# A change to a kernel

A Trainium2 kernel in Tile. Each change is traced through the code before it is run; then its result is given, and at the end why.

## The inputs

From the reference program:

~~~python
D_MODEL = 1024
BATCH = 1
SEQ = 512
DEPTH = 2
DEC_BATCH = 8
DEC_SEQ = 8
PAST_LEN = 256
PAGE_SIZE = 128
PLE_DIM = 256
D_FF = 4 * D_MODEL
RMS_EPS = 1e-6
ROPE_THETA = 10000.0
N_HEADS = 16
HEAD_DIM = D_MODEL // N_HEADS
KV_HEADS = 4
Q_PER_KV = N_HEADS // KV_HEADS
Q_DIM = N_HEADS * HEAD_DIM
KV_DIM = KV_HEADS * HEAD_DIM
N_BRANCH = 3
CMP_BLOCK = 32
CMP_HIDDEN = 4 * HEAD_DIM
SEL_BLOCK = 64
CMP_PER_SEL = SEL_BLOCK // CMP_BLOCK
TOP_N = 16
WINDOW = 512
Q_BLOCK = 128
NSA_IN = Q_DIM + 6 * KV_DIM + N_BRANCH * N_HEADS
FORCED_CUR = 3e4
FORCED_FIRST = 2e4
HG_EXPAND = 128
HG_HEADS = D_MODEL // HG_EXPAND
HG_DK = HG_EXPAND
HG_DV = D_MODEL // HG_HEADS
HG_CHUNK = 64
HG_IN = 4 * D_MODEL
N_ATTN_LAYERS = (DEPTH + 1) // 2
N_REC_LAYERS = DEPTH // 2
kernel_name = 'nsa_hgrn2_hybrid_step'
_first_inputs = setup_inputs
_narrow_inputs = setup_inputs
~~~

The reference program's inputs, by name, type and shape:

~~~text
x_prompt: float32 [1, 512, 1024]
x_sample: float32 [8, 8, 1024]
cache_nsa_kv: float32 [1, 20, 128, 4, 4, 64]
state_nsa_win: float32 [1, 8, 256, 2, 4, 64]
state_hgrn: float32 [1, 8, 8, 128, 128]
page_table: int32 [8, 2]
p_prompt: float32 [2, 1, 512, 256]
p_sample: float32 [2, 8, 8, 256]
norm_mix: float32 [2, 1024]
norm_mlp: float32 [2, 1024]
norm_ple: float32 [2, 1024]
norm_final: float32 [1024]
nsa_w_in: float32 [1, 1024, 2608]
nsa_cmp_pe: float32 [1, 2, 32, 64]
nsa_cmp_w1: float32 [1, 2, 32, 64, 256]
nsa_cmp_w2: float32 [1, 2, 256, 64]
nsa_w_out: float32 [1, 1024, 1024]
hg_w_in: float32 [1, 1024, 4096]
hg_lb_logits: float32 [1, 1024]
hg_norm: float32 [1, 128]
hg_w_out: float32 [1, 1024, 1024]
mlp_w1: float32 [2, 1024, 4096]
mlp_w2: float32 [2, 4096, 1024]
ple_w_proj: float32 [2, 256, 1024]
ple_w_gate: float32 [2, 1024, 1024]
~~~

## The kernel

This version passes the check below. Parts that the changes do not touch are left out, as marked.

~~~python
from contextlib import ExitStack
import numpy as np
import concourse.bass as bass
import concourse.tile as tile
from concourse import mybir
F32 = mybir.dt.float32
F32R = mybir.dt.float32r
BF = mybir.dt.bfloat16
I32 = mybir.dt.int32
AF = mybir.ActivationFunctionType
OP = mybir.AluOpType
AX = mybir.AxisListType
PSUM = bass.MemoryType.PSUM
DRAM = bass.MemoryType.DRAM
TP, DB, DT = 512, 8, 8
NT = TP + DB * DT
H2 = NT // 2
D, KT = 1024, 8
NH, HD, KVH, PER = 16, 64, 4, 4
# ... lines 20 to 23 left out
MCOL = 280
CD_BUFS, PH_BUFS, WCOL = 2, 3, 1072
RATE0, RATE = 0.5, (1, 0.6, 0.8, 2.5)
HFILL0, HFILL = 4, 1.5
NQD = 1
Q3B = 1
VAT, PM6, PM7 = (1, 3, 5), 6, 8
LAG = 2
ON_POOL = (0, 0, 0, 0, 1, 0)
# ... lines 33 to 38 stand in the diff
DU = 0
MAGIC = 0x5F3759DF
def pack(w):
    k, m = w.shape
    return np.ascontiguousarray(w.reshape(k // 128, 128, m // 128, 128).transpose(2, 1, 0, 3))
def shape_constants():
    f32 = np.float32
    half = HD // 2
    inv = (f32(10000.0) ** (-np.arange(half, dtype=f32) / f32(half))).astype(f32)
    pos = np.concatenate([np.arange(TP), np.tile(PAST + np.arange(DT), DB)]).astype(f32)
# ... lines 49 to 53 left out
    cols = {}
    cols["ident"] = np.eye(128, dtype=f32)
    cols["causal"] = np.where(p[None, :] > p[:, None], f32(NEG), f32(0))
    t = np.arange(TP).reshape(4, 128)
    n = np.arange(16)
    vis = (32 * (n[None, None, :] + 1) - 1) <= t[:, :, None]
    cols["cadd"] = np.where(vis, f32(0), f32(NEG)).transpose(1, 0, 2).reshape(128, 64)
    cols["cmul"] = vis.astype(f32).transpose(1, 0, 2).reshape(128, 64)
    cols["hmask"] = (p[:, None] // 16 == np.arange(4)[None, :]).astype(f32)
    cols["dadd"] = np.where(np.arange(DT)[None, :] > (p % DT)[:, None], f32(NEG), f32(0))
# ... lines 64 to 66 left out
    cols["seq"] = sq
    off, parts, at = {}, [], 0
    for k, v in cols.items():
# ... lines 70 to 130 left out
OUTS = {
# ... lines 132 to 150 left out
def program(tc, A, O):
    nc = tc.nc
    ctx = ExitStack()
    pool = lambda n, bufs, **k: ctx.enter_context(tc.tile_pool(name=n, bufs=bufs, **k, reuse_waits="tile"))
    cst = pool("cst", 1)
    wp = pool("wp", 3)
    tmp = pool("tmp", 4)
    small = pool("small", 2)
    psum = {}
    def banks(nd, ns):
        if psum.get("n") == (nd, ns):
            return
        if psum:
            psum.pop("es").close()
        psum["n"] = nd, ns
        es = psum["es"] = ExitStack()
        psum["d"] = es.enter_context(tc.tile_pool(name="pd", bufs=nd, space=PSUM, reuse_waits="tile"))
        psum["s"] = es.enter_context(tc.tile_pool(name="ps", bufs=ns, space=PSUM, reuse_waits="tile"))
    def pair():
        return psum["d"].tile([128, 2, 512], F32, name="d")
    def bank():
        return psum["s"].tile([128, 512], F32, name="s")
    dr = pool("dr", 1, space=DRAM)
    V, S, G, T = nc.vector, nc.scalar, nc.gpsimd, nc.tensor
    def store(out, src):
        return nc.sync.dma_start(out, src)
    def load(out, src):
        return nc.sync.dma_start(out, src)
    def split_hi(out, src, scale=None):
        S.activation(out, src, AF.Copy, **({} if scale is None else {"scale": scale}))
    def split_lo(out, src, hi, on=None):
        (on or V).tensor_tensor(out, src, hi.bitcast(F32), op=OP.subtract)
# ... lines 183 to 190 stand in the diff
        rs = raw[:, :n]
        load(rs, src)
        split_hi(hi[:, :n], rs)
        (lo_on or V).tensor_tensor(lo[:, :n], rs, hi[:, :n].bitcast(F32), op=OP.subtract)
# ... lines 195 to 201 stand in the diff
                z = T.matmul(out[h], hi[:, k], xh[:, k, sl], start=k == 0, stop=False)
                if h == 0 and pin is not None and k == pin + 1:
                    tc.keep_in_program_order(z)
                T.matmul(out[h], hi[:, k], xl[:, k, sl], start=False, stop=False)
            for h in range(2):
                sl = slice(h * H2, (h + 1) * H2)
                T.matmul(out[h], lo[:, k], xh[:, k, sl], start=False, stop=k == nk - 1)
            yield
    def dense(hi, lo, xh, xl, mid=None):
        o = pair()
        for k, _ in enumerate(dense_steps(hi, lo, xh, xl, (o[:, 0, :H2], o[:, 1, :H2]), pin=mid)):
            if k == mid:
                late()
        late()
        return o[:, :, :H2]
    def chain_steps(*gens):
        for z in gens:
            yield from z
    def late():
        if hold["late"]:
            hold["late"].pop(0)()
# ... lines 223 to 225 left out
    def new_xres():
        return xq.tile([128, 5120], F32, name="X")[:, :KT * NT].rearrange("p (k n) -> p k n", k=KT)
    def xpool(name, side):
        es = ExitStack()
        return es, es.enter_context(tc.tile_pool(name=name, bufs=1, side=side, reuse_waits="tile"))
    e0, p0 = xpool("x0", "right")
    nes = ExitStack()
    at, qp = [nes.enter_context(tc.tile_pool(name=n, bufs=1, side="right", reuse_waits="tile")) for n in ("at", "qp")]
    banks(*BK)
    hold = {"X": new_xres(), "late": []}
    X = hold["X"]
# ... lines 237 to 243 left out
    C = lambda n: con[:, OFF[n][0]:OFF[n][0] + OFF[n][1]]
    ident = C("ident")
    onesr = cst.tile([128, 128], F32R, name="onesr")
    z = tmp.tile([128, NT], F32, name="t")[:, :128]
    G.memset(z, 1.0)
    G.tensor_copy(onesr, z)
    ones = onesr.bitcast(F32)
    identb = cst.tile([128, 128], BF, name="identb")
    R = cst.tile([128, NT], F32, name="R")
    RT = cst.tile([128, 8], F32, name="RT")
    def newton_rsqrt(y, a, w, n=128):
        ti = small.tile([128, 8], I32, name="nwi")[:n]
        u = small.tile([128, 8], F32, name="nwu")[:n]
        V.tensor_scalar(ti[:, :w], a.bitcast(I32), 1, None, op0=OP.arith_shift_right)
        V.tensor_scalar(y.bitcast(I32), ti[:, :w], -1, MAGIC, op0=OP.mult, op1=OP.add)
        for _ in range(3):
            V.tensor_tensor(u[:, :w], y, y, op=OP.mult)
            V.scalar_tensor_tensor(u[:, :w], u[:, :w], -0.5, a, op0=OP.mult, op1=OP.mult)
            V.scalar_tensor_tensor(y, u[:, :w], 1.5, y, op0=OP.add, op1=OP.mult)
    def norm_parts(m, gi, xh, xl):
        X = hold["X"]
        g = gains[:, gi, m:m + 1]
        S.activation(xh[:, m], X[:, m], AF.Copy, scale=g)
        V.scalar_tensor_tensor(xl[:, m], X[:, m], g, xh[:, m].bitcast(F32), op0=OP.mult, op1=OP.subtract)
    def norm_square(m, on):
        X = hold["X"]
        if m == 0:
            hold["ssq"] = cst.tile([128, NT], F32, name="ssq")
            S.activation(hold["ssq"], X[:, m], AF.Square)
        else:
            sq = tmp.tile([128, NT], F32, name="t")
            S.activation(sq, X[:, m], AF.Square)
            on.tensor_tensor(hold["ssq"], hold["ssq"], sq, op=OP.add)
    def norm_tile(m, gi, xh, xl):
# ... lines 278 to 296 stand in the diff
        for i in range(2):
            on, z = (V, G)[i], rt[i].bitcast(F32)
            dg = tmp.tile([128, NT], F32R, name="t")
            on.tensor_tensor(dg[:, :TP].rearrange("p (j n) -> p j n", j=4), ident[:, None, :].to_broadcast([128, 4, 128]),
# ... lines 301 to 309 stand in the diff
        return p.tile([128, KT, NT], F32R, name="xh"), p.tile([128, KT, NT], F32R, name="xl")
    xh, xl = new_x(p0)
    for m in range(KT):
        norm_parts(m, 0, xh, xl)
    load(con, A["const"])
    V.tensor_copy(identb, ident)
    first.append(piece(A["w_k"][1]))
    for m in range(KT):
        norm_square(m, G if m % 3 == 1 else V)
    norm_end()
    hold["late"].insert(0, lambda: None)
    def out_steps(src, oh, ol, ks, got, single=False):
        hi, lo = piece(src[len(got)])
        if single:
            o = [bank()[:, :H2] for _ in range(2)]
        else:
            z = pair()
            o = z[:, 0, :H2], z[:, 1, :H2]
        got.append((hi, lo, o, None if single else z[:, :, :H2]))
        yield from dense_steps(hi, lo, oh, ol, o, ks=ks)
    def add_out(src, oh, ol, after, got=(), ks=None):
        def add(m, p):
            X = hold["X"]
            if isinstance(p, list):
                for h in range(2):
                    x = X[:, m, h * H2:h * H2 + H2]
                    V.tensor_tensor(x, x, p[h], op=OP.add)
            else:
                V.tensor_tensor(two(X[:, m]), two(X[:, m]), p, op=OP.add)
            after(m)
        for m, (hi, lo, o, p) in enumerate(got):
# ... lines 341 to 346 left out
    def nsa(after):
        es = nes
        npool = lambda n, bufs, e=es: e.enter_context(tc.tile_pool(name=n, bufs=bufs, side="right", reuse_waits="tile"))
# ... lines 350 to 352 left out
        gate = at.tile([128, 5, 48], F32, name="gate")
# ... lines 354 to 366 left out
        def rope_out(p, out, scale, on=V):
# ... lines 368 to 395 left out
        def comp_h(kind, cd):
            src = (kC, vC)[kind]
            ci = wp.tile([128, WCOL], F32, name="wr", bufs=4)[:, :1024].rearrange("p (l n) -> p l n", l=16)
# ... lines 399 to 404 left out
            for q in range(4):
# ... lines 406 to 414 left out
                hi, lo = piece(A["w_c1"][kind, q], (4, 2, 128), lo_on=G)
# ... lines 416 to 423 left out
            for m in range(2):
                pb = small.tile([128, 1], F32, name="peb")
# ... lines 426 to 439 left out
        def comp_v(cd):
# ... lines 441 to 445 left out
            p, pd = bank(), bank()
# ... lines 447 to 463 left out
        wait = []
        for m, (out, name) in enumerate(outs):
            wait.append((k_proj(m), out, name, m % 2))
# ... lines 467 to 471 left out
            while wait and not hold["late"]:
                p, out, name, i = wait.pop(0)
# ... lines 474 to 481 left out
        pb = npool("pb", 2, pe_)
        VS = pb.tile([128, 4, 2, 4, 128], F32R, name="VS", bufs=1)
        def v_proj(c):
            acc = [bank() for _ in range(4)]
            last = pair()
            acc.append(last[:, 0])
            k0 = 0
            for n in (3, 3, 2):
                hi, lo = piece(A["w_v"][c, :, k0:k0 + n], (n, MCOL))
                for kk in range(n):
                    k = k0 + kk
                    for j, o in enumerate(TOFF):
                        sl = slice(o, o + 128)
# ... lines 495 to 525 left out
        def q_steps(m):
            hi, lo = piece(A["w_q"][m], lo_on=G)
# ... lines 528 to 572 left out
        def decode_steps():
# ... lines 574 to 581 left out
            for b in range(DB):
                kk = wp.tile([128, WCOL], F32, name="dk", tag="wr", bufs=4)
                kw = kk[:, :528].rearrange("p (g n) -> p g n", g=2)
                ks = kk[:, 528:].rearrange("p (g n) -> p g n", g=2)
# ... lines 586 to 628 left out
                t, acc = bank(), bank()
# ... lines 630 to 650 left out
            st["ol"] = p0.tile([128, KT, NT], F32R, name="ol", tag="xh")
# ... lines 652 to 655 left out
        def group_ops(g):
# ... lines 657 to 660 left out
            kh = pb.tile([128, 2, TP], F32R, name="kh", bufs=1)
            kl = pb.tile([128, 2, TP], F32R, name="kl", bufs=1)
            Q = [pb.tile([128, 2, TP], F32R, name=f"qs{r}", bufs=1) for r in range(2)]
# ... lines 664 to 669 left out
            src = kk2[me, gp, :, :TP]
# ... lines 671 to 675 left out
        def scores(i, g, j, br, ops):
            kh, kl, Q = ops
# ... lines 678 to 682 left out
            if j == 0:
                E = Eb[:, e0:e0 + 1024].rearrange("p (b r n) -> p r b n", b=2, r=4)
# ... lines 685 to 698 left out
                s2 = sm.rearrange("p (r b) -> p r b", r=4)
# ... lines 700 to 705 left out
            E = Eb[:, e0:e0 + 4 * W].rearrange("p (r n) -> p r n", r=4)
# ... lines 707 to 732 left out
        def values(g, j, br, E):
            gi, gp = g % 2, g // 2
            if br == 0:
                st["acc"] = bank()
            acc = st["acc"]
            def pv(kt, ph, pl):
                T.matmul(acc, VS[:, kt, br, g], ph, start=br == 0 and kt == 0, stop=False)
                T.matmul(acc, VS[:, kt, br, g], pl, start=False, stop=False)
            def pc(ph):
                T.matmul(acc, vcS[:, g], ph, start=False, stop=True)
                lo_ = tmp.tile([128, NT], F32, name="t")[:64, :512]
                S.activation(lo_, acc[64:], AF.Copy)
                for r in range(2):
                    V.tensor_tensor(qT[r * 64:r * 64 + 64, g * 2:g * 2 + 2, j * 128:j * 128 + 128],
                                    acc[:64].rearrange("p (a r q) -> p r a q", a=2, r=2)[:, r],
                                    lo_.rearrange("p (a r q) -> p r a q", a=2, r=2)[:, r], op=OP.add)
            for kt in range(j + 1):
                t = bank()
                for r in range(4):
                    T.transpose(t[:, r * 128:r * 128 + 128], E[:, r, kt * 128:kt * 128 + 128], ident)
                ph = pb.tile([128, 512], F32R, name="ph", bufs=PH_BUFS)
                pl = pb.tile([128, 512], F32R, name="pl", bufs=PH_BUFS)
                split_hi(ph, t)
                split_lo(pl, t, ph)
                products_of(lambda kt=kt, ph=ph, pl=pl: pv(kt, ph, pl), LAG)
                yield
            if br == 1:
                while ("pcT", g) not in st:
                    next(st["fill"])
                pm = tmp.tile([128, NT], F32, name="t")[:, :512]
                ph = pb.tile([128, 512], F32R, name="ph", bufs=PH_BUFS)
                G.tensor_tensor(pm[:64].rearrange("p (r q) -> p r q", r=4),
                                st["pcT", g][:, j, None, :].to_broadcast([64, 4, 128]),
                                hmask[:64, :, None].to_broadcast([64, 4, 128]), op=OP.mult)
                split_hi(ph[:64], pm[:64])
                G.tensor_tensor(ph[64:], pm[:64], ph[:64].bitcast(F32), op=OP.subtract)
                products_of(lambda: pc(ph), LAG)
                yield
# ... lines 771 to 774 left out
        def weave(gens, rate):
            gens = list(gens)
            while gens:
                for z in list(gens):
                    if next(z, z) is z:
                        gens.remove(z)
                st["due"] += rate
                while st["due"] >= 1:
                    st["due"] -= 1
                    next(st["fill"], None)
# ... lines 785 to 803 left out
        st["fill"] = chain_steps(cmp_steps(0), *[z for g in range(1, 4) for z in (q_steps(2 * g), q_steps(2 * g + 1), cmp_steps(g))],
                                 decode_steps(), first_out())
        Es = {}
        pend, plo, got = [], [], []
        st["parts"] = 0
        def parts():
            if ("q", 7) in st and "oh" not in st:
                st["oh"] = p0.tile([128, KT, NT], F32R, name="oh", tag="xl")
# ... lines 812 to 820 left out
                    ON[4 + (g == 3)].tensor_tensor(st["ol"][:, k, :TP], qT[:, k, :TP], st["oh"][:, k, :TP].bitcast(F32), op=OP.subtract)
# ... lines 822 to 830 left out
        for _ in range(N0):
# ... lines 832 to 843 left out
        for _ in range(NX):
# ... lines 845 to 849 left out
        e1, p1 = xpool("x1", "left")
        add_out(A["w_o"], st["oh"], st["ol"], after(p1), got, (6, 7))
        es.close()
        return e1, p1
    def hgrn(after):
        es = ExitStack()
        hp = lambda n, bufs, e=es: e.enter_context(tc.tile_pool(name=n, bufs=bufs, side="right", reuse_waits="tile"))
        h1 = hp("h1", 1)
        h2e = ExitStack()
        h2 = hp("h2", 2, h2e)
# ... lines 860 to 862 left out
        for z in qds:
            G.memset(z, 0.0)
        nl = LEVELS.shape[1]
        lev = h1.tile([128, nl], mybir.dt.uint8, name="lev")
        for c0, c1 in ((0, WCOL), (WCOL, nl)):
            z = wp.tile([128, WCOL], I32, name="lraw", tag="wr", bufs=4)[:, :c1 - c0]
            load(z, A["levels"][:, c0:c1])
            V.tensor_copy(lev[:, c0:c1], z)
        hn = h1.tile([128, 1], F32, name="hn")
        load(hn, A["h_n"])
        seq = C("seq")
        lb = h1.tile([128, 4, 8], F32, name="lb")
        load(lb[:, 0], A["h_lb"][:, 0])
        V.tensor_tensor(lb[:, 1], lb[:, 0], lb[:, 0], op=OP.subtract)
        S.activation(lb[:, 1], lb[:, 1], AF.Exp)
        V.reciprocal(lb[:, 2], lb[:, 1])
        V.tensor_tensor(lb[:, 1], lb[:, 1], lb[:, 2], op=OP.mult)
        V.tensor_tensor(lb[:, 2], lb[:, 1], lb[:, 1], op=OP.subtract)
        V.tensor_scalar(lb[:, 3], lb[:, 2], -1.0, 1.0, op0=OP.mult, op1=OP.add)
        def values(c):
            w = [piece(A["h_i"][c, hf], (4, 256)) for hf in range(2)]
# ... lines 884 to 891 stand in the diff
                    T.matmul(acc, xh[:, k, sl], hi, start=k == 0, stop=False)
                    T.matmul(acc, xh[:, k, sl], lo, start=False, stop=False)
                    T.matmul(acc, xl[:, k, sl], hi, start=False, stop=k == 7)
                    if k % 2:
                        yield
                S.activation(vt[:, j, cs], acc, AF.Copy, scale=RT[:, j:j + 1])
            yield
        def pairs(z):
# ... lines 900 to 909 stand in the diff
            t = h2.tile([128, NT], F32, name=name)
            V.tensor_tensor(two(t), p, two(R), op=OP.mult)
            return t
        def project(h):
            ps = []
            yield from products(A["h_q"][h], ps)
            if h == 0:
                yield from products(A["h_f"][h], ps)
            q, sg = [tmp.tile([128, NT], F32, name="t") for _ in range(2)]
            V.tensor_tensor(two(q), ps[0], two(R), op=OP.mult)
            S.activation(sg, q, AF.Sigmoid)
            q3 = h2.tile([128, 3, H2], F32, name="q3", bufs=Q3B)
            V.scalar_tensor_tensor(q3[:, :2].rearrange("p b a -> p a b"), pairs(q), 128.0 ** -0.5, pairs(sg), op0=OP.mult, op1=OP.mult)
            if h:
                yield from products(A["h_f"][h], ps)
            k = evac(ps[1], "k")
            f = h2.tile([128, NT], F32, name="f")
            S.activation(f, k, AF.Sigmoid)
            S.activation(k, k, AF.Sigmoid, scale=-1.0)
            V.tensor_scalar(f, f, lb[:, 3, h:h + 1], lb[:, 2, h:h + 1], op0=OP.mult, op1=OP.add)
            V.tensor_scalar(k, k, lb[:, 3, h:h + 1], None, op0=OP.mult)
            heads[h] = q3, k, f
# ... lines 932 to 938 stand in the diff
            V.scalar_tensor_tensor(g, g, hn, sg, op0=OP.mult, op1=OP.mult)
            gates[h] = g
# ... lines 941 to 947 stand in the diff
                split_lo(ol[:, k], oG[:, k], oh[:, k])
            yield
        def out_sum(m, k0, k1):
# ... lines 951 to 957 stand in the diff
        def levels(h):
            q3, k, f = heads.pop(h)
            S0 = h2.tile([128, DB, 128], F32, name="S0")
            load(S0.rearrange("p b v -> p (b v)"), A["h_s"][h])
            At = h2.tile([128, NT], F32, name="At")
            q = h2.tile([128, NT], F32, name="qf")
            V.tensor_tensor(pairs(q), q3[:, :2].rearrange("p b a -> p a b"), pairs(f), op=OP.mult)
            S.activation(q3[:, 2], pairs(q)[:, :, 1], AF.Copy)
            z = [bank(), bank()]
            for c in range(5):
                r, n = (slice(0, 128), 64) if c < 4 else (slice(64, 128), 32)
# ... lines 969 to 971 left out
            for r, p, o, nc_, n in ((slice(0, 128), z[0], 0, 2, 64), (slice(0, 128), z[1], 256, 2, 64), (slice(64, 128), z[1][:, 384:], TP, 1, 32)):
                src = p[r, :nc_ * 3 * n].rearrange("p (c x a) -> p c x a", c=nc_, x=3)
                dst = At[r, o:o + nc_ * 2 * n].rearrange("p (c a x) -> p c x a", c=nc_, x=2)
                i = ident[r, 128 - 2 * n:].rearrange("p (a x) -> p x a", x=2)[:, None]
                V.tensor_tensor(dst, src[:, :, :2], i.to_broadcast([r.stop - r.start, nc_, 2, n]), op=OP.mult)
                V.copy_predicated(dst[:, :, 1], lev[r, at:at + nc_ * n].rearrange("p (c a) -> p c a", c=nc_), src[:, :, 2])
# ... lines 978 to 980 left out
            for lvl in range(7):
                m = 1 << lvl
                n = NT if lvl < 3 else TP
# ... lines 984 to 986 left out
                if lvl:
                    p = bank()
# ... lines 989 to 1012 left out
                if m == 4:
                    T8 = tn
# ... lines 1015 to 1018 left out
        def outputs(h):
            hv = slice(h * 128, h * 128 + 128)
            q, k, S0, At, Tm, T8 = states.pop(h)
            p, pk = bank(), bank()
            for c in range(4):
                T.transpose(p[:, c * 128:c * 128 + 128], k[:, c * 128:c * 128 + 128], ident)
            T.transpose(pk[:, :128], k[:, 448:], ident)
            kT = h2.tile([128, 5, 128], F32, name="kT", bufs=1)
            S.activation(kT[:, :4], four(p), AF.Copy)
            S.activation(kT[:, 4], pk[:, :128], AF.Copy)
            U = bank()
            for c in range(4):
                T.matmul(U[:, c * 128:c * 128 + 128], kT[:, c], vt[:, c, hv], start=True, stop=True)
            St = h2.tile([128, 4, 128], F32, name="St", bufs=1)
            V.tensor_copy(St[:, 0], U[:, :128])
            for c in range(1, 4):
                V.scalar_tensor_tensor(St[:, c], St[:, c - 1], Tm[:, c:c + 1], U[:, c * 128:c * 128 + 128],
                                       op0=OP.mult, op1=OP.add)
            store(O["o_sp"][h], St[:, 3])
            vm = h2.tile([128, DB, 128], F32, name="vm", bufs=1)
            G.tensor_tensor(vm, vt[:, 4, None, hv].to_broadcast([128, DB, 128]),
                            seq[:, :, None].to_broadcast([128, DB, 128]), op=OP.mult)
            yield
            po, pod = bank(), bank()
            for c in range(4):
                o = po[:, c * 128:c * 128 + 128]
                T.matmul(o, At[:, c * 128:c * 128 + 128], vt[:, c, hv], start=True, stop=c == 0)
                if c:
                    T.matmul(o, q[:, c * 128:c * 128 + 128], St[:, c - 1], start=False, stop=True)
            T.matmul(pod[:64, :128], At[64:, TP:], vt[64:, 4, hv], start=True, stop=False)
            qd = qds[h % len(qds)]
            S.activation(qd.rearrange("p (b x) -> p b x", x=72)[:, :, :8], q[:, TP:].rearrange("p (b t) -> p b t", b=DB), AF.Copy)
# ... lines 1051 to 1065 stand in the diff
            for c, (r, z) in enumerate(src):
                S.activation(o[:r, c], z, AF.Square, accum_out=ss[:r, c:c + 1])
            V.memset(ss[64:, 4:5], 0.0)
            V.tensor_scalar(ss[:, :5], ss[:, :5], 1.0 / 128, EPS, op0=OP.mult, op1=OP.add)
            newton_rsqrt(ss[:, 8:13], ss[:, :5], 5)
            for c, (r, z) in enumerate(src):
                S.activation(o[:r, c], z, AF.Copy, scale=ss[:r, 8 + c:9 + c])
            yield
            p, pk = bank(), bank()
            for c in range(4):
                T.transpose(p[:, c * 128:c * 128 + 128], o[:, c], ident)
            T.transpose(pk[:, :64], o[:64, 4], ident[:64, :64])
            g = gates.pop(h)
# ... lines 1079 to 1084 stand in the diff
                for z in list(gens):
                    if next(z, z) is z:
                        gens.remove(z)
                    due += rate
                    while due >= 1:
                        due -= 1
                        next(fill, None)
            for _ in fill:
                pass
        heads, states, gates = {}, {}, {}
        for _ in range(DU):
            pair()
# ... lines 1097 to 1103 stand in the diff
                fill.append(project(h + 2))
            if h in VAT:
                fill.append(values(VAT.index(h) + 1))
            if h == 6:
                fill += [out_gate(7), out_parts(0, range(6))] + [out_sum(m, 0, 6) for m in range(PM6)]
            if h == 7:
                fill = [out_parts(6, [6])] + [out_sum(m, 0, 7) for m in range(PM6, PM7)]
            weave([outputs(h), levels(h + 1)] if h < 7 else [outputs(7)], chain_steps(*fill), HFILL)
        for _ in out_parts(7, [7]):
            pass
        h2e.close()
        e3, p3 = xpool("x3", "left")
        banks(*BK)
        f = after(p3)
        for m in range(8):
            for _ in out_sum(m, 6 if m < PM6 else 7 if m < PM7 else 0, 8):
                pass
            late()
# ... lines 1122 to 1129 stand in the diff
            hh = hp[c % 2].tile([128, 8, NT], F32R, name="hh")
            hl = hp[c % 2].tile([128, 8, NT], F32R, name="hl")
            hid[c] = hh, hl
            for m in range(8):
                hi, lo = piece(A["w1"][l, c * 8 + m], lo_on=G if c == 0 and m == 0 else V)
                p = dense(hi, lo, xh, xl)
                r = tmp.tile([128, NT], F32, name="t")
                r2 = tmp.tile([128, NT], F32, name="t")
                S.activation(two(r), p, AF.Relu)
                S.activation(hh[:, m], r, AF.Square)
                G.tensor_tensor(r2, r, r, op=OP.mult)
                split_lo(hl[:, m], r2, hh[:, m])
        def down(c):
            for m in range(8):
                hi, lo = piece(A["w2"][l, c, m])
                p = dense(hi, lo, *hid[c])
                X = hold["X"]
                t = tmp.tile([128, NT], F32, name="t")
                V.tensor_tensor(two(t), p, two(R2), op=OP.mult)
                V.tensor_tensor(X[:, m], X[:, m], t, op=OP.add)
                if c == 3:
                    after(m)
        up(0)
        R2 = hp[1].tile([128, NT], F32, name="R2")
        S.activation(R2, R, AF.Square)
        for c in range(4):
# ... lines 1156 to 1171 stand in the diff
            S.activation(t, t, AF.Sigmoid)
            for h in range(2):
                x = t[:, h * H2:h * H2 + H2]
                V.tensor_tensor(x, pr[h], x, op=OP.mult)
            X = hold["X"]
            V.tensor_tensor(X[:, m], X[:, m], t, op=OP.add)
            after(m)
        last = None
        for m in range(8):
            p = dense(*piece(A["p_g"][l, m]), xh, xl, MID if m == 1 else None)
            if last is not None:
                out(*last)
            if m % 4 == 0:
                wh, wl = piece(A["p_p"][l, m // 4], (4, 2, 128))
            pr = [bank()[:, :H2] for _ in range(2)]
            for _ in dense_steps(wh[:, m % 4], wl[:, m % 4], ph, pl, pr, 2):
                pass
# ... lines 1189 to 1208 stand in the diff
            sl = slice(hf * H2, hf * H2 + H2)
            t = tmp.tile([128, NT], F32, name="t")[:, :H2]
            V.tensor_tensor(t, p, R[:, sl], op=OP.mult)
            S.activation(t, t, AF.Sigmoid)
            V.tensor_tensor(t, pr, t, op=OP.mult)
            V.tensor_tensor(X[:, m, sl], X[:, m, sl], t, op=OP.add)
            if m == 0:
                S.activation(ssq, X[:, m, sl], AF.Square)
            else:
                sq = tmp.tile([128, NT], F32, name="t")[:, :H2]
                S.activation(sq, X[:, m, sl], AF.Square)
                (G if m < 7 else V).tensor_tensor(ssq, ssq, sq, op=OP.add)
            S.activation(X[:, m, sl], X[:, m, sl], AF.Copy, scale=g6[:, m:m + 1])
        def final(hf, ssq):
            sl = slice(hf * H2, hf * H2 + H2)
            p, a = bank(), small.tile([128, 8], F32, name="na")
            for j in range(3):
                T.matmul(p[:W3, j:j + 1], ssq[:, j * W3:j * W3 + W3], ones[:, :1], start=True, stop=True)
# ... lines 1227 to 1272 stand in the diff
            def f(m):
                if m == 0:
                    nx[gi] = new_x(p) if p is not None else (None, None)
                norm_tile(m, gi, *nx[gi])
            return f
        return bind
    e1, p1 = nsa(after(2))
# ... lines 1280 to 1286 stand in the diff
    ple(0, after(1)(p2))
    e1.close()
    xh, xl = nx[1]
    norm_end()
    e3, p3 = hgrn(after(3))
# ... lines 1292 to 1301 stand in the diff
def kernel(**inputs):
    import concourse.bacc as bacc
    from concourse.bass_utils import run_bass_kernel_spmd
    arrays = host_in(inputs)
    nc = bacc.Bacc("TRN2", target_bir_lowering=False, num_devices=1)
    A = {n: nc.dram_tensor(n, a.shape, mybir.dt.from_np(a.dtype), kind="ExternalInput").ap() for n, a in arrays.items()}
    O = {n: nc.dram_tensor(n, s, F32, kind="ExternalOutput").ap() for n, s in OUTS.items()}
    with tile.TileContext(nc, schedule_with_timeline_sim=True) as tc:
        program(tc, A, O)
    r = run_bass_kernel_spmd(nc, [arrays], core_ids=[0])
    return host_out({n: r.results[0][n] for n in OUTS})
~~~

## The check

Each version is built for the chip and then run in the instruction-level simulator with its race detector on. The run must end, and the outputs must be finite and agree with the reference within bounds. A version can fail by a data race, a semaphore race, a deadlock, NaN or inf, wrong values, a read of memory that it has not written, or a refusal by the build. The simulator fills memory that was never written with NaN and refuses most reads of bytes that still belong to an earlier tile. Tile gives a tile its slot at its first write; tiles of one tag take their slots in the order in which the code first writes them, while other ready work may be reordered; a deadlock over slots is found when the kernel is built. The race detector takes semaphore waits and drains, with what follows from them, as order. Queue order serves between TensorE's matmuls and transposes, except in the row-tile case below; on another engine it does not order a compute instruction's write after an earlier compute instruction's read, whatever the distance. It also counts as data races, when nothing orders them, two engines on one PSUM bank and 32-partition quadrant, reads included; two matmuls from different row tiles of one tiling mode into one bank and quadrant; and two Pool instructions in which different Q7 cores both read or both write the same 16 partitions, the cores being counted from each operand's start partition. A wait on an engine's compute instruction covers its earlier compute instructions. Most reads of SBUF or PSUM bytes last written under another tensor's name are refused, padding included.

## Change 1, to the kernel above

~~~diff
--- before.py
+++ after.py
@@ -33,6 +33,13 @@
 NV = (3, 2, 3, 2)
 N0 = 3
 NX = 2
+XF = 1
+HPRE = 4
+LM = (1, 7), (2, 5)
+FP = 0
+NPR = 3
+P0 = 0
+VB, SL = 1, 1
 BK = 2, 4
 BL = 1, 6
 MID = 4
@@ -183,8 +190,8 @@
     def piece(src, shape=(8, 128), lo_on=None, keep=None):
         n = int(np.prod(shape))
         raw = wp.tile([128, WCOL], F32, name="wr", bufs=4)
-        if keep:
-            hi, lo = [keep[0].tile([128, n], F32R, name=f"{z}{keep[1]}") for z in ("kh", "kl")]
+        if keep is not None:
+            hi, lo = keep[:, :n], keep[:, n:2 * n]
         else:
             hi = wp.tile([128, WCOL], F32R, name="wh")
             lo = wp.tile([128, WCOL], F32R, name="wl")
@@ -195,7 +202,19 @@
         pat = "p (a b) -> p a b" if len(shape) == 2 else "p (a b c) -> p a b c"
         kw = dict(zip("abc", shape))
         return hi[:, :n].rearrange(pat, **kw), lo[:, :n].rearrange(pat, **kw)
-    def dense_steps(hi, lo, xh, xl, out, nk=8, ks=None, pin=None):
+    def dense_steps(hi, lo, xh, xl, out, nk=8, ks=None, pin=None, xl_at=None):
+        if xl_at is not None:
+            for ph in range(2):
+                for k in range(nk):
+                    for h in range(2):
+                        sl = slice(h * H2, (h + 1) * H2)
+                        if ph == xl_at:
+                            T.matmul(out[h], hi[:, k], xl[:, k, sl], start=ph == 0 and k == 0, stop=ph == 1 and k == nk - 1)
+                        else:
+                            T.matmul(out[h], hi[:, k], xh[:, k, sl], start=ph == 0 and k == 0, stop=False)
+                            T.matmul(out[h], lo[:, k], xh[:, k, sl], start=False, stop=ph == 1 and k == nk - 1)
+                    yield
+            return
         for k in ks or range(nk):
             for h in range(2):
                 sl = slice(h * H2, (h + 1) * H2)
@@ -278,19 +297,15 @@
         norm_parts(m, gi, xh, xl)
         norm_square(m, G if m < 7 else V)
     def norm_sums():
-        p = bank()
+        p = hold["sums"] = bank()
         ssq = hold["ssq"]
         for j, o in enumerate(TOFF):
             T.matmul(p[:, j:j + 1], ssq[:, o:o + 128], ones[:, :1], start=True, stop=True)
         a = small.tile([128, 8], F32, name="na")
         V.tensor_scalar(a[:, :5], p[:, :5], 1.0 / D, EPS, op0=OP.mult, op1=OP.add)
         newton_rsqrt(RT[:, :5], a[:, :5], 5)
-    def norm_spread(whole=False):
-        if whole:
-            o = pair()
-            o, o2 = o[:, 0], o[:, 1]
-        else:
-            o, o2 = bank(), bank()
+    def norm_spread():
+        o, o2 = bank(), hold["sums"][:, 64:128]
         rt = [small.tile([128, 8], F32R, name=f"rt{i}") for i in range(2)]
         V.tensor_copy(rt[0][:, :5], RT[:, :5])
         V.tensor_tensor(rt[1][:, :5], RT[:, :5], rt[0][:, :5].bitcast(F32), op=OP.subtract)
@@ -301,9 +316,9 @@
                              z[:, :4, None].to_broadcast([128, 4, 128]), op=OP.mult)
             on.tensor_tensor(dg[:, TP:], ident[:, 64:], z[:, 4:5].to_broadcast([128, 64]), op=OP.mult)
             T.matmul(o, onesr, dg[:, :TP], start=i == 0, stop=i == 1)
-            T.matmul(o2[:, :64], onesr, dg[:, TP:], start=i == 0, stop=i == 1)
+            T.matmul(o2, onesr, dg[:, TP:], start=i == 0, stop=i == 1)
         S.activation(R[:, :TP], o, AF.Copy)
-        S.activation(R[:, TP:], o2[:, :64], AF.Copy)
+        S.activation(R[:, TP:], o2, AF.Copy)
     def norm_end():
         hold["late"] = [norm_sums, norm_spread]
     def new_x(p):
@@ -884,8 +899,8 @@
             cs = slice(c * 256, c * 256 + 256)
             for j, o in enumerate(TOFF):
                 if j % 2 == 0:
-                    z = pair()
-                acc = z[:, j % 2, :256]
+                    z = bank() if c < VB else pair()
+                acc = z[:, j % 2 * 256:j % 2 * 256 + 256] if c < VB else z[:, j % 2, :256]
                 for k in range(8):
                     hi, lo = [y[:, k % 4] for y in w[k // 4]]
                     sl = slice(o, o + 128)
@@ -900,10 +915,10 @@
             return z.rearrange("p (a b) -> p a b", b=2)
         def four(z):
             return z.rearrange("p (c n) -> p c n", c=4)
-        def products(src, got):
+        def products(src, got, xl_at=None):
             hi, lo = piece(src)
             o = pair()
-            yield from dense_steps(hi, lo, xh, xl, (o[:, 0, :H2], o[:, 1, :H2]))
+            yield from dense_steps(hi, lo, xh, xl, (o[:, 0, :H2], o[:, 1, :H2]), xl_at=xl_at)
             late()
             got.append(o[:, :, :H2])
         def evac(p, name):
@@ -932,7 +947,7 @@
             yield
         def out_gate(h):
             ps = []
-            yield from products(A["h_g"][h], ps)
+            yield from products(A["h_g"][h], ps, 0 if h == 7 and XF else None)
             g = evac(ps[0], "g")
             sg = tmp.tile([128, NT], F32, name="t")
             S.activation(sg, g, AF.Sigmoid)
@@ -941,7 +956,7 @@
             yield
         def out_parts(h, ks):
             if h == 0:
-                hold["o"] = new_x(p2)
+                hold["o"] = [p2.tile([128, KT, NT], F32R, name=n, tag=g) for n, g in ((("oh", "xl"), ("ol", "xh")) if XF else (("oh", "xh"), ("ol", "xl")))]
             oh, ol = hold["o"]
             for k in ks:
                 split_hi(oh[:, k], oG[:, k])
@@ -951,7 +966,7 @@
             hi, lo = piece(A["h_o"][m, :, k0:k1], (k1 - k0, 128))
             oh, ol = hold["o"]
             o = pair()
-            yield from dense_steps(hi, lo, oh[:, k0:k1], ol[:, k0:k1], (o[:, 0, :H2], o[:, 1, :H2]), nk=k1 - k0)
+            yield from dense_steps(hi, lo, oh[:, k0:k1], ol[:, k0:k1], (o[:, 0, :H2], o[:, 1, :H2]), nk=k1 - k0, xl_at=1 if (m == 0 or k0) and XF else None)
             X = hold["X"]
             V.tensor_tensor(two(X[:, m]), two(X[:, m]), o[:, :, :H2], op=OP.add)
             yield
@@ -1051,15 +1066,18 @@
             for b in range(DB):
                 T.matmul(pod[:64, :128], qd[:, b * 64:b * 64 + 64], S0[:, b], start=False, stop=b == DB - 1)
             yield
-            for x in range(2):
-                Ud = bank()
-                T.matmul(Ud, kT[:, 4], vm[:, 4 * x:4 * x + 4], start=True, stop=True)
-                for y in range(4):
-                    b = 4 * x + y
-                    V.scalar_tensor_tensor(S0[:, b], S0[:, b], T8[:, 64 + b:65 + b], Ud[:, y * 128:y * 128 + 128],
-                                           op0=OP.mult, op1=OP.add)
-            store(O["o_ss"][h], S0.rearrange("p b v -> p (b v)"))
-            yield
+            def update():
+                for x in range(2):
+                    Ud = bank()
+                    T.matmul(Ud, kT[:, 4], vm[:, 4 * x:4 * x + 4], start=True, stop=True)
+                    for y in range(4):
+                        b = 4 * x + y
+                        V.scalar_tensor_tensor(S0[:, b], S0[:, b], T8[:, 64 + b:65 + b], Ud[:, y * 128:y * 128 + 128],
+                                               op0=OP.mult, op1=OP.add)
+                store(O["o_ss"][h], S0.rearrange("p b v -> p (b v)"))
+                yield
+            if h < 7 or not SL:
+                yield from update()
             ss = small.tile([128, 16], F32, name="ss")
             o = h2.tile([128, 5, 128], F32, name="o", bufs=1)
             src = [(128, po[:, c * 128:c * 128 + 128]) for c in range(4)] + [(64, pod[:64, :128])]
@@ -1079,6 +1097,8 @@
             V.tensor_tensor(oG[:, h, :TP], p, g[:, :TP], op=OP.mult)
             V.tensor_tensor(oG[:, h, TP:], pk[:, :64], g[:, TP:], op=OP.mult)
             yield
+            if h == 7 and SL:
+                yield from update()
         def weave(gens, fill, rate):
             gens, due = list(gens), 0
             while gens:
@@ -1097,7 +1117,10 @@
         for _ in project(0):
             pass
         banks(2, 4)
-        weave([levels(0)], chain_steps(values(0), project(1)), HFILL0)
+        fill = chain_steps(values(0), project(1))
+        for _ in range(HPRE):
+            next(fill)
+        weave([levels(0)], fill, HFILL0)
         for h in range(8):
             fill = [out_gate(h)]
             if h < 6:
@@ -1122,8 +1145,7 @@
             f(m)
         es.close()
         return e3, p3
-    def mlp(l, after):
-        es = ExitStack()
+    def mlp(l, after, es):
         hp = [es.enter_context(tc.tile_pool(name=f"hid{i}", bufs=1, reuse_waits="tile")) for i in range(2)]
         hid = {}
         def up(c):
@@ -1156,16 +1178,18 @@
             if c < 3:
                 up(c + 1)
             down(c)
-        es.close()
+        return hp
+    def ple_in(l, z):
+        ph, pl = [z[:, i * NT:(i + 2) * NT].rearrange("p (k n) -> p k n", k=2) for i in (0, 2)]
+        for k in range(2):
+            pt = wp.tile([128, WCOL], F32, name="wr", bufs=4)[:, :NT]
+            load(pt, A["p"][l][:, k])
+            split_hi(ph[:, k], pt)
+            split_lo(pl[:, k], pt, ph[:, k])
+        return ph, pl
     def ple(l, after):
         es = ExitStack()
-        q = es.enter_context(tc.tile_pool(name="ple", bufs=1, reuse_waits="tile"))
-        pt = q.tile([128, 2, NT], F32, name="pt")
-        load(pt, A["p"][l])
-        ph = q.tile([128, 2, NT], F32R, name="pth")
-        pl = q.tile([128, 2, NT], F32R, name="ptl")
-        split_hi(ph, pt)
-        split_lo(pl, pt, ph)
+        ph, pl = ple_in(l, es.enter_context(tc.tile_pool(name="ple", bufs=1, reuse_waits="tile")).tile([128, 4 * NT], F32R, name="pa"))
         def out(m, pr, p):
             t = tmp.tile([128, NT], F32, name="t")
             V.tensor_tensor(two(t), p, two(R), op=OP.mult)
@@ -1189,20 +1213,23 @@
             last = m, pr, p
         out(*last)
         es.close()
-    def last_ple(l):
-        es = ExitStack()
-        q = es.enter_context(tc.tile_pool(name="ple", bufs=1, reuse_waits="tile"))
+    def last_ple(l, hp):
+        a, b, c, d = [hp[i].tile([128, KT * NT], F32R, name=n, tag=g) for i, n, g in ((0, "pa", "hh"), (0, "pb", "hl"), (1, "pc", "hh"), (1, "pd", "hl"))]
+        ph, pl = ple_in(l, a)
+        cols = lambda z, i: z[:, i * 2048:i * 2048 + 2048]
+        kept = {3: cols(b, 0), 4: cols(b, 1), 5: cols(c, 0), 6: cols(d, 0), 7: cols(d, 1)}
+        wpr = {0: piece(A["p_p"][l, 0], (4, 2, 128), keep=a[:, 4 * NT:4 * NT + 2048])}
+        wg = {}
+        def gate(m):
+            wg[m] = piece(A["p_g"][l, m], keep=kept.get(m))
         banks(*BL)
-        hold["late"][1] = lambda: norm_spread(True)
-        pt = q.tile([128, 2, NT], F32, name="pt")
-        load(pt, A["p"][l])
-        ph = q.tile([128, 2, NT], F32R, name="pth")
-        pl = q.tile([128, 2, NT], F32R, name="ptl")
+        s2 = hp[1].tile([128, NT], F32, name="s2", tag="R2")
         X, g6 = hold["X"], gains[:, 6]
         W3 = H2 // 3
-        wg, wpr = {}, {}
-        def half(w, k, o, xs, sl, end):
-            T.matmul(o, w[0][:, k], xs[0][:, k, sl], start=k == 0, stop=False)
+        def half(w, k, o, xs, sl, end, later=False):
+            z = T.matmul(o, w[0][:, k], xs[0][:, k, sl], start=k == 0, stop=False)
+            if later:
+                tc.keep_in_program_order(z)
             T.matmul(o, w[0][:, k], xs[1][:, k, sl], start=False, stop=False)
             T.matmul(o, w[1][:, k], xs[0][:, k, sl], start=False, stop=end)
         def out(m, hf, p, pr, ssq):
@@ -1227,46 +1254,58 @@
             V.tensor_scalar(a[:W3, :3], p[:W3, :3], 1.0 / D, EPS, op0=OP.mult, op1=OP.add)
             rt = small.tile([128, 8], F32, name="rt")
             newton_rsqrt(rt[:W3, :3], a[:W3, :3], 3, W3)
-            o = bank()
-            for j in range(3):
-                dg = small.tile([128, 128], F32, name="dg")
-                V.tensor_scalar(dg[:W3, :W3], ident[:W3, :W3], rt[:W3, j:j + 1], None, op0=OP.mult)
-                T.matmul(o[:, j * W3:j * W3 + W3], ones[:W3], dg[:W3, :W3], start=True, stop=True)
-            r = q.tile([128, H2], F32, name="rl")
-            S.activation(r, o[:, :H2], AF.Copy)
-            for m in range(KT):
-                (G if m % 3 == 2 else V).tensor_tensor(X[:, m, sl], X[:, m, sl], r, op=OP.mult)
-                store(O["y"][:, m, sl], X[:, m, sl])
-        wait = []
+            def rest(pin=False):
+                o = bank()
+                for j in range(3):
+                    dg = small.tile([128, 128], F32, name="dg")
+                    V.tensor_scalar(dg[:W3, :W3], ident[:W3, :W3], rt[:W3, j:j + 1], None, op0=OP.mult)
+                    z = T.matmul(o[:, j * W3:j * W3 + W3], ones[:W3], dg[:W3, :W3], start=True, stop=True)
+                    if pin:
+                        tc.keep_in_program_order(z)
+                r = tmp.tile([128, NT], F32, name="t")[:, :H2]
+                S.activation(r, o[:, :H2], AF.Copy)
+                for m in range(KT):
+                    (G if m % 3 == 2 else V).tensor_tensor(X[:, m, sl], X[:, m, sl], r, op=OP.mult)
+                    store(O["y"][:, m, sl], X[:, m, sl])
+            return rest
+        wait, spread, later, prs = [], [], False, {}
+        def project(m, sl, o):
+            w = [z[:, m % 4] for z in wpr[m // 4]]
+            for k in range(2):
+                half(w, k, o, (ph, pl), sl, k == 1)
+            prs[m] = o
         for hf in range(2):
-            ssq = q.tile([128, H2], F32, name=f"ssq{hf}")
+            ssq = s2[:, hf * H2:hf * H2 + H2]
             sl = slice(hf * H2, hf * H2 + H2)
             for m in range(8):
                 if not hf:
-                    wg[m] = piece(A["p_g"][l, m], lo_on=G if m in (2, 4, 6) else V, keep=(q, m) if m > 2 else None)
-                p = bank()[:, :H2]
+                    gate(m)
+                zp = pair() if P0 and not hf and m == 0 else None
+                if not hf and m == 0:
+                    for i in range(NPR):
+                        project(i, sl, bank()[:, :H2] if zp is None or i else zp[:, 1, :H2])
+                p = bank()[:, :H2] if zp is None else zp[:, 0, :H2]
                 for k in range(8):
-                    half(wg[m], k, p, (xh, xl), sl, k == 7)
-                if hf or m:
-                    late()
+                    half(wg[m], k, p, (xh, xl), sl, k == 7, later)
+                    later = False
+                    if not hf and (m, k) in LM:
+                        late()
+                        later = True
+                if m == FP and spread:
+                    spread.pop()(True)
+                    later = True
                 while wait and not hold["late"]:
                     z = wait.pop(0)
                     out(*z)
                     if z[0] == 7:
-                        final(z[1], z[4])
-                if not hf and m == 0:
-                    split_hi(ph, pt)
-                    split_lo(pl, pt, ph)
-                if not hf and m % 4 == 0:
-                    wpr[m // 4] = piece(A["p_p"][l, m // 4], (4, 2, 128), lo_on=G if m else V, keep=(q, m // 4))
-                pr = bank()[:, :H2]
-                w = [z[:, m % 4] for z in wpr[m // 4]]
-                for k in range(2):
-                    half(w, k, pr, (ph, pl), sl, k == 1)
-                wait.append((m, hf, p, pr, ssq))
+                        spread.append(final(z[1], z[4]))
+                if not hf and m == 4:
+                    wpr[1] = piece(A["p_p"][l, 1], (4, 2, 128), lo_on=G, keep=cols(c, 1))
+                if m not in prs:
+                    project(m, sl, bank()[:, :H2] if zp is None else zp[:, 1, :H2])
+                wait.append((m, hf, p, prs.pop(m), ssq))
         out(*wait.pop())
-        final(1, ssq)
-        es.close()
+        final(1, ssq)()
     nx = {}
     def after(gi):
         def bind(p):
@@ -1280,7 +1319,9 @@
     e0.close()
     xh, xl = nx[2]
     norm_end()
-    mlp(0, after(4)(p1))
+    he = ExitStack()
+    mlp(0, after(4)(p1), he)
+    he.close()
     xh, xl = nx[4]
     norm_end()
     e2, p2 = xpool("x2", "right")
@@ -1292,10 +1333,12 @@
     e2.close()
     xh, xl = nx[3]
     norm_end()
-    mlp(1, after(5)(p3))
+    he = ExitStack()
+    hp = mlp(1, after(5)(p3), he)
     xh, xl = nx[5]
     norm_end()
-    last_ple(1)
+    last_ple(1, hp)
+    he.close()
     e3.close()
     psum["es"].close()
     ctx.close()
~~~

### Trace

1. The diff, hunk by hunk:
- Constants: `XF`, `HPRE = 4`, `LM = (1, 7), (2, 5)`, `FP = 0`, `NPR = 3`, `P0 = 0`, `VB, SL = 1, 1`. `BK = 2, 4` and `BL = 1, 6` stay as context.
- `piece`: `keep` becomes an AP cut into hi and lo.
- `dense_steps`: new `xl_at` path in two phases.
- `norm_sums`/`norm_spread`: the sums bank is kept in `hold["sums"]`, and its columns 64 to 127 serve as `o2`.
- `values(c)`: for c = 0, two groups share one `s` bank.
- `products`, `out_gate`, `out_sum`: pass `xl_at`. `out_parts` swaps tags `xh`/`xl` in `p2`.
- `outputs`: the state update of head 7 moves to the end. The fill of `levels(0)` starts four steps earlier.
- `mlp`: the `hid` pools stay open. `ple_in` stages through tag `wr`.
- `last_ple`: new tiles under tags `hh`, `hl`, `R2`; early projections; `late()` called inside the k loop; `final` split in two.
- The calls at the end open and close `he`.

2. `piece` with `keep`. For shape (8,128) or (4,2,128), n = 1024, so hi is columns 0:1024 and lo is 1024:2048 of a 2048-column view. `cols(z, 1)` ends at 4096. The view in `a` runs from 2304 to 4352. All lie within 4608 columns. `ph` is `a[:, 0:1152]` and `pl` is `a[:, 1152:2304]`, so nothing overlaps.

3. `xl_at` flags. With `xl_at` = 0, the first matmul is hi·xl at ph 0, k 0, start True; the last is lo·xh at ph 1, k = nk-1, stop True. With `xl_at` = 1, hi·xh starts and hi·xl at ph 1 stops. Each product hi·xh, lo·xh, hi·xl occurs once per k. `out[0]` and `out[1]` are the two banks of a pair, so neither start clears the other's bits.

4. Does sharing the sums bank spoil a group? The five `start=True, stop=True` columns are complete before `RT` exists, and `o2`'s matmuls need `dg`, built from `RT`. The start at i = 0 clears only finished bits, and i = 1 adds. The vector read of `p[:, :5]` precedes through `RT`. The arithmetic holds, but the tile now lives until `S.activation(R[:, TP:], o2, AF.Copy)`. That lifetime matters in step 8.

5. `values(0)`: j = 0 fills columns 0:256 through k = 7, then j = 1 starts in 256:512. The Trainium skill's PSUM page says a `first_mm` clears bits of the bank and not data, so j = 0's finished sum stays. The ACT read of j = 0 and the writes of j = 1 are on one tile, whose same-bank accesses by two engines are serialized. Levels' own bank count stands partly in omitted lines and is not guessed.

6. `out_parts(0, ...)`: `oh` takes the `xl` slot, last read in phase 0 of `out_gate(7)`; `ol` takes the `xh` slot, last read in phase 1. The fill list of h = 6 places `out_gate(7)` before `out_parts`, and `project(7)` ran at h = 5. Both releases come first.

7. Head 7's `update` reads `kT`, `vm`, `T8`, `S0` after the gate step. No later head claims those slots, and `weave` finishes before `h2e.close()`. In `last_ple`, `wh`/`wl` have three buffers and only m = 0, 1, 2 use them; m = 3 to 7 sit in b, c, d. Hidden tiles are read for the last time in `down(2)` and `down(3)`, so their slots become free. `s2` replaces `R2` after `down(3)`.

8. PSUM slots in `last_ple`. `banks(*BL)` gives pool `pd` one pair and pool `ps` six one-bank slots. Every `bank()` is named "s", so all share those six. `P0 = 0` makes `zp` None, hence the pair is never used. Trace, hf = 0:
- m = 0: `for i in range(NPR): project(i, sl, bank()...)` first-writes pr0, pr1, pr2: slots 1 to 3. Then `p = bank()` is p0: slot 4. `wait` is empty. No `late()` at m = 0.
- m = 1: p1 takes slot 5. At (1, 7) `late()` runs `norm_sums`, whose bank takes slot 6. `hold["late"]` still holds `norm_spread`, so `while wait and not hold["late"]` does not run `out`.
- m = 2: `p = bank()` is p2 and its first write is at k = 0. It would be the seventh live tile.

9. Can any of the six be released before p2's first matmul?
- p0 and pr0 are read by `out(0, ...)`, which uses `R[:, sl]` and is traced after the k loop of m = 2.
- p1, pr1 and pr2 are read by later `out` calls.
- The sums bank is written and read again by `norm_spread`, reached only at (2, 5).

A tile's release depends on all of its accessors, so none is free.

10. Could reordering rescue it? `norm_spread` also calls `o = bank()`, the eighth live tile. It is first written after p2 in the code, and tiles of one tag keep that order. Even placed before p2 it would find no slot: the six holders need `R`, and `R` needs `o`. So p2 waits for a release, the releases wait for `R`, and `R` waits for a slot behind p2. The cycle does not depend on timing.

11. Does the old count fit, as a check of the method? Formerly: p0, pr0, p1, sums, pr1, p2 makes six in all, with sums released after its vector read. The spread used the idle pair through `norm_spread(True)`. It fits six exactly. The change adds two early projections net of order, prolongs sums, and moves `o` from the pair into `ps`: eight needed against six.

12. Remaining places. In `final`, `rest` takes a single `bank()` and a `tmp` tile. `ssq` halves are disjoint columns of `s2`, each wholly written at m = 0 before its read. `he.close()` comes before `e3.close()`, last opened first closed. None of these is met before step 8's cycle.

13. Weighing: the only fault found is the slot cycle in pool `ps` at m = 2 of the first half of `last_ple`. It is certain on every schedule and is met while the kernel is built, before any simulated access. The forecast is a deadlock over PSUM slots.

Verdict before the run: it deadlocks (chance of passing: 4 in 100).

### Result

The version deadlocked.

~~~text
DeadlockException: Deadlock detected!
Tile s_18305 (needed by I-18313, InstMatmult from kernel.py::318) is waiting for a slot of tag 's' (without tag= or offset=, a tile's tag is its name) of pool 'ps' (bufs=6); all of that tag's slots are held by s_18182, s_18189, s_18196, s_18203, s_18234, s_18286.
If the tiles on a line above must be live at the same time, raise bufs= for their tag or give some of them another tag.
  line 1352, in kernel: with tile.TileContext(nc, schedule_with_timeline_sim=True) as tc:
~~~

## Trying a fix

Steps 8 and 10 found it: s_18305 is the spread's `o`; the id gaps suggest the holders are pr0 to pr2, p0, p1, p2, the sums bank already released. `P0 = 1` uses the idle pair. Separately, `FP = 0` tests `spread` before it fills, so the first half's `rest` never runs.

~~~diff
--- before.py
+++ after.py
@@ -37,7 +37,7 @@
 HPRE = 4
 LM = (1, 7), (2, 5)
-FP = 0
+FP = 1
 NPR = 3
-P0 = 0
+P0 = 1
 VB, SL = 1, 1
 BK = 2, 4
~~~

The pair takes p0 and pr0. Tag `s` then needs pr1, pr2, p1, sums, p2 and `o`, exactly six, and `R` releases pr1, p1, sums and `o` before p3. With `FP = 1`, `final` of the first half fills `spread` at m = 0 of the second half and m = 1 pops it, so both halves of `y` are stored. The second half needs few banks there. The remaining risk is the untested part of the change, such as the reused hidden tiles or the pinned matmuls. Chance of passing: 86 in 100.

The patched version passed the check.

The run confirms that the patched version passes, though not on a chip. The patch cures the fault: two tiles leave tag `s` for the idle pair, and all three early projections stay. It gives up that idle pair. No run tested `P0` or `FP` alone; that `FP = 0` skips `rest` is read from the code.

## Why change 1 failed

Tile gives a slot at a tile's first write and frees it only after every accessor, so the tiles of a tag that are written earlier and wait for `R` must fit in `bufs` beside the tile of that tag that produces `R`. Before the change, `norm_spread(True)` took that tile from the idle pair.

A second rule concerns `spread`: a closure that is consumed at one fixed `m` must be stored before that test. `final` of the first half is appended in the `while` loop at m = 0 of the second half, after `if m == FP and spread`. With `FP = 0` no later `m` matches, and the end runs only `final(1, ssq)()`. The first half's `O["y"]` would stay unwritten; the build stopped before that could show.

On a chip. The build stops while the instructions are being ordered, so no program exists and nothing reaches a chip.

The trace in hindsight. The forecast was right. The part of step 10 that decides it holds: the releases need `R` and `R` needs `o`. The message names the waiting tile and the holders; the link through `R` is read from the code.

Steps 8 and 10 are false on the blocked tile: "It would be the seventh live tile", "the eighth live tile" and "p2 waits for a release". By the id gaps p2 is among the holders and the waiting tile is the spread's `o`. The sums bank, "slot 6" in step 8, is not. Step 9's "so none is free" is false with them, since p2 did get a slot. The list shows only that sums held no slot; that it had been released is inferred, and the run does not show how. Step 10's "Even placed before p2 it would find no slot: the six holders need `R`" counts sums as a holder, so the list does not bear it out.

Step 11 is false in "The change adds two early projections net of order": the former six already include pr0 and pr1, so only pr2 is added, and with `o` that gives eight if sums is counted. The message shows seven: six holders and the waiting `o`.

Step 12 looked at `rest` for its tiles but not for whether it is reached, so it missed that `FP = 0` never pops `spread`.

The patched version passed with the `p2` tag swap and `values(0)` in it, so the check finds no fault there; no run tested either alone.

To carry over. When a change issues projections early and moves the tile that produces a shared scale into the same PSUM tag, count the tiles of that tag that are first written before it and whose readers need that scale. The producer's own tile must fit beside them in `bufs`. When it also defers work into a list, check that the list is filled before the only test that empties it.
